# A change to a kernel

A Trainium2 kernel in raw Bass. Each change is traced through the code before it is run; then its result is given, and at the end why.

## The inputs

From the reference program:

~~~python
D_MODEL = 1024
BATCH = 1
SEQ = 512
DEPTH = 2
D_CONV = D_MODEL
CONV_WIDTH = 3
RET_HEADS = 4
RET_QK_DIM = 128
RET_V_DIM = 256
RET_QK = RET_HEADS * RET_QK_DIM
RET_V = RET_HEADS * RET_V_DIM
CHUNK = 128
ROPE_BASE = 10000.0
D_FF = 4 * D_MODEL
EPS = 1e-6
MAX_START = 1024
IN_SIZES = (D_CONV, D_CONV, D_CONV, RET_QK, RET_QK, RET_V, RET_V, D_MODEL, D_MODEL)
D_IN = 3 * D_CONV + 2 * RET_QK + 2 * RET_V + 2 * D_MODEL
DEPTH_2 = 1
MEM_LEN = 256
NSA_HEADS = 8
NSA_KV_HEADS = 2
NSA_HEAD_DIM = 64
NSA_REP = NSA_HEADS // NSA_KV_HEADS
CMP_BLOCK = 32
CMP_STRIDE = 16
SEL_BLOCK = 64
N_SELECT = 16
WINDOW = 512
Q_BLOCK = 128
NSA_WIDTH = NSA_HEADS * NSA_HEAD_DIM
KV_WIDTH = NSA_KV_HEADS * NSA_HEAD_DIM
GMLP_WIDTH = 256
GMLP_GROUPS = 4
GMLP_CHUNK = 128
CONV_WIDTH_2 = 256
CONV_TAPS = 31
MIX_WIDTH = NSA_WIDTH + GMLP_WIDTH + CONV_WIDTH_2
IN_WIDTH = sum(IN_SPLITS)
XATTN_HEADS = 4
XATTN_HEAD_DIM = D_MODEL // XATTN_HEADS
D_FF_2 = 2816
FFN_CONV_TAPS = 3
NEG_INF = -1e30
def setup_inputs(seed=0):
    out = dict(first_inputs(seed))
    for name, value in second_inputs(seed + 1).items():
        if name != "x":
            out[name + "_2"] = value
    return out
def setup_inputs(seed=0):
    import zlib
    import numpy as np
    out = dict(_drawn_inputs(seed))
    spreads = {}
    factors = {'ret_norm': 6.43,
     'mix_norm_g_2': 3.499,
     'gmlp_ln_g_2': 8.0,
     'gmlp_ln_b_2': 8.0,
     'gmlp_bs_2': 8.0,
     'conv_dw_b_2': 3.565,
     'conv_ln_g_2': 6.051,
     'conv_ln_b_2': 7.83,
     'mix_out_g_2': 3.609,
     'xattn_norm_g_2': 8.0,
     'mem_norm_g_2': 8.0,
     'ffn_norm_g_2': 4.938,
     'ffn_dw_b_2': 4.994,
     'final_norm_g_2': 2.913}
    for name, (base, spread) in spreads.items():
        noise = np.random.default_rng([zlib.crc32(name.encode()), seed]).standard_normal(out[name].shape)
        drawn = base * np.exp(spread * noise) if base else spread * noise
        out[name] = __import__('jax').numpy.asarray(drawn.astype(out[name].dtype))
    for name, factor in factors.items():
        out[name] = (out[name] * factor).astype(out[name].dtype)
    return out
~~~

## The kernel

This version passes the check below. Parts that the changes do not touch are left out, as marked.

~~~python
from contextlib import ExitStack
import numpy as np
import concourse.bass as bass
from concourse import mybir
F32 = mybir.dt.float32
F32R = mybir.dt.float32r
I32 = mybir.dt.int32
ALU = mybir.AluOpType
ACT = mybir.ActivationFunctionType
AX = mybir.AxisListType.X
P = 128
T = 512
D = 1024
KB = D // P
NC = T // P
LAYERS = 2
HEADS = 4
DV = 256
EPS = 1e-6
PANEL = KB * P
TWO_PI = 2 * np.pi
PI_1 = np.float32(6.28125)
PI_2 = np.float32(np.float64(TWO_PI) - np.float64(PI_1))
PI_3 = np.float32(np.float64(TWO_PI) - np.float64(PI_1) - np.float64(PI_2))
ROUND = np.float32(1.5 * 2 ** 23)
PI_UNDER = float(np.nextafter(np.float32(np.pi), np.float32(0)))
VV, QK, CC, CU, CB, G, GA, CONV, GB, RET, WO = 0, 8, 16, 24, 32, 40, 48, 56, 64, 72, 80
UP0, UP1, DN0, UP2, DN1, UP3, DN2, DN3 = 88, 96, 104, 112, 120, 128, 136, 144
UNITS = 152
LAYER_SPLITS = 72
LAYER_SRC = 48
W_IN_COL = {QK: 3 * D, VV: 4 * D, CC: D, CU: 2 * D, CB: 0, G: 5 * D, GA: 6 * D, GB: 7 * D}
U2 = LAYERS * UNITS
NSA_HEADS, NSA_KV, HD, REP = 8, 2, 64, 4
# ... lines 35 to 37 left out
MEM = 256
# ... lines 39 to 58 left out
U_END = FFN + 68
ITS = [(c, g) for c in range(NC) for g in range(NSA_KV)]
STEPS2 = [(it, b, c, g) for it, (c, g) in enumerate(ITS) for b in range(2)]
GM_STEP, CV_STEP, TAPS_IN_STEP = 3, 11, (3, 4, 5, 5)
PART_ORDER = [4, 5, 6, 7, 0, 1, 2, 3]
TINY = 1e-30
# ... lines 65 to 71 stand in the diff
V2_END = V2_PE + 2 * CMP_BLOCK
C2_LOADS = 16
NEG = -1e30
S_COLS = [T - P * j for j in range(NC)]
S_AT = [(0, 0), (1, 0), (2, 0), (1, S_COLS[1])]
P_AT = [sum(S_COLS[:j]) for j in range(NC)]
def layer_stack_kernel(nc, d, out):
    ctx = ExitStack()
    with ctx:
        def sb(name, shape, dt=F32):
            return ctx.enter_context(nc.sbuf_tensor(name, shape, dt))
        def sem(name):
            return ctx.enter_context(nc.semaphore(name))
        x = sb("x", [P, KB * T])
        raw = [sb(f"raw{i}", [P, KB, P]) for i in range(2)]
        wh = [sb(f"wh{i}", [P, KB, P], F32R) for i in range(4)]
        wl = [sb(f"wl{i}", [P, KB, P], F32R) for i in range(4)]
        with nc.sbuf_tensor("a_f32", [P, 2 * KB * T], F32) as a_f32:
            af = a_f32
        ah, al = sb("ah", [P, KB * T], F32R), sb("al", [P, KB * T], F32R)
# ... lines 92 to 97 left out
        d1, d2 = sb("d1", [P, KB * T]), sb("d2", [P, KB * T])
        with (nc.sbuf_tensor("decay_t", [P, HEADS * T], F32) as decay_t, nc.sbuf_tensor("cos_t", [P, T], F32) as cos_t,
              nc.sbuf_tensor("sin_t", [P, T], F32) as sin_t):
            decay, cos, sin = decay_t, cos_t, sin_t
        hp = [sb(f"hp{i}", [P, TAPS - 1 + T]) for i in range(2)]
        ln_rows = sb("ln_rows", [P, 2, DV])
        diag = sb("diag", [P, P])
        tril = sb("tril", [P, P])
        cmp_add, cmp_keep = sb("cmp_add", [P, NC, N_CMP]), sb("cmp_keep", [P, NC, N_CMP])
        k_cmp = [sb(f"k_cmp{g}", [P, N_CMP]) for g in range(NSA_KV)]
        v_cmp = sb("v_cmp", [N_CMP, NSA_KV, HD])
        cmp_hid = [sb(f"cmp_hid{i}", [P, N_CMP]) for i in range(2)]
        cmp_w2 = [sb(f"cmp_w2{i}", [P, HD]) for i in range(2)]
        gates = sb("gates", [P, NC, GATES])
        vectors2 = sb("vectors2", [P, V2_END])
        p_cmp = sb("p_cmp", [P, REP, N_CMP])
        row = sb("row", [P, 12, REP])
# ... lines 115 to 121 stand in the diff
        tmp2 = sb("tmp2", [P, T])
        ident = sb("ident", [P, P])
        mean_d = sb("mean_d", [P, P])
        mean_v = sb("mean_v", [P, P])
# ... lines 126 to 135 stand in the diff
        ffn_taps = vectors2[:, V2_FFN:V2_PE].rearrange("p (l k) -> p l k", k=2 * FB)
        cmp_pe = [vectors2[:, V2_PE + i * CMP_BLOCK:V2_PE + (i + 1) * CMP_BLOCK] for i in range(2)]
        acc2, rstd_x = d2[:, 5 * T:6 * T], d2[:, 4 * T:5 * T]
        acc, sq, rstd2 = d2[:, 0:T], d2[:, T:2 * T], d2[:, 2 * T:3 * T]
        cos_r, sin_r = d2[:, 3 * T:4 * T], d2[:, 4 * T:5 * T]
        p_dec = [d1[:, 1280 * i:1280 * (i + 1)] for i in range(2)]
        o_at = [(t[:, at:at + T], t[:, at + T:at + 2 * T]) for t, at in ((d2, 4 * T), (d2, 6 * T), (d1, 2560), (d1, 0))]
        o_sum = d1[:, 2560 + 2 * T:2560 + 3 * T]
        v_tok = cf[:, KB * T:2 * KB * T].rearrange("p (c v) -> p c v", c=NC)
        q_t = [cf[:, f * T:(f + 1) * T] for f in range(4)]
        k_att = [[cf[:, (4 + 2 * b + g) * T:(5 + 2 * b + g) * T] for g in range(2)] for b in range(2)]
        v_att = [cf[:, (8 + b) * T:(9 + b) * T].rearrange("p (c v) -> p c v", c=NC) for b in range(2)]
        cmp_in = [cf[:, (10 + i) * T:(11 + i) * T] for i in range(2)]
        v_ln = cf[:, 10 * T:12 * T].rearrange("p (c v) -> p c v", c=NC)
# ... lines 150 to 166 left out
        part_x = [tmp2[:], tmp[0][:]]
        mem_vt = cf[:, 10 * T:14 * T]
        xq_t = [d1[:, f * T:(f + 1) * T] for f in range(KB)]
        x_p = bf[:, 0:2 * T].rearrange("p (c m) -> p c m", c=NC)
        x_pt = d2[:, 2 * T:4 * T].rearrange("p (m q) -> p m q", m=2)
        unit_ps = [ctx.enter_context(nc.psum_tensor(f"unit_ps{i}", [P, T], F32)) for i in range(2)]
        aux = ctx.enter_context(nc.psum_tensor("aux", [P, 4, T], F32))
# ... lines 174 to 179 stand in the diff
        vec_in, const_in, pos_in = sem("vec_in"), sem("const_in"), sem("pos_in")
        ones_set = sem("ones_set")
        in_src, in_hi, in_lo = sem("in_src"), sem("in_hi"), sem("in_lo")
# ... lines 183 to 192 stand in the diff
        win_done, att_v, z_act, gate_tok = sem("win_done"), sem("att_v"), sem("z_act"), sem("gate_tok")
        z_tr, cmp_mm, cmp_gelu, cmp_out = sem("z_tr"), sem("cmp_mm"), sem("cmp_gelu"), sem("cmp_out")
        gm_tr, gm_var, gm_std, gm_ready, ws_ready, mix_mm, mixed = (sem("gm_tr"), sem("gm_var"), sem("gm_std"), sem("gm_ready"),
                                                             sem("ws_ready"), sem("mix_mm"), sem("mixed"))
        mem_sq, mem_rms, mem_scaled, mem_tr, mem_hi, mem_lo = (sem("mem_sq"), sem("mem_rms"), sem("mem_scaled"), sem("mem_tr"),
                                                               sem("mem_hi"), sem("mem_lo"))
        s_att, s_cmp, shift_att, shift_cmp = sem("s_att"), sem("s_cmp"), sem("shift_att"), sem("shift_cmp")
        exp_att, exp_cmp, p_ready, pc_ready = sem("exp_att"), sem("exp_cmp"), sem("p_ready"), sem("pc_ready")
        t_att, pt_ready, o_att, o_taken = sem("t_att"), sem("pt_ready"), sem("o_att"), sem("o_taken")
        cv_sum, cv_mean, cv_cen, cv_sq, cv_sqs, cv_var, cv_std, cv_n, cv_y = (sem(n) for n in (
            "cv_sum", "cv_mean", "cv_cen", "cv_sq", "cv_sqs", "cv_var", "cv_std", "cv_n", "cv_y"))
        part_src, part_sqd, part_sum, part_ms, part_std = (sem(n) for n in ("part_src", "part_sqd", "part_sum", "part_ms", "part_std"))
        src2 = sem("src2")
        mv_tr, mv_ready, gm_ms_out = sem("mv_tr"), sem("mv_ready"), sem("gm_ms_out")
        xs_mm, xs_shift, x_exp, xp_ready, xt_mm, xt_copy, xo_mm = (sem(n) for n in (
            "xs_mm", "xs_shift", "x_exp", "xp_ready", "xt_mm", "xt_copy", "xo_mm"))
        ffn_src, ffn_tap, ffn_pre, ffn_silu = sem("ffn_src"), sem("ffn_tap"), sem("ffn_pre"), sem("ffn_silu")
        gained, rstd_half, fin_x = sem("gained"), sem("rstd_half"), [sem(f"fin_x{i}") for i in range(2)]
        out_st = sem("out_st")
        dve_begun, pe_begun = sem("dve_begun"), sem("pe_begun")
        block = ctx.enter_context(nc.Block())
        def blk(t, f):
            return t[:, bass.ds(f * T, T)]
        def units(eng, n, body):
            with eng.Fori(0, n // 4) as i:
                for j in range(4):
                    body(i * 4 + j, j)
        @block.sync
# ... lines 221 to 227 stand in the diff
                        sp.wait_ge(w_lo, u + 1)
# ... lines 229 to 235 stand in the diff
                load(RET, w_sq["w_ret_out"], k_l, 0)
                load(WO, w_sq["w_o"], k_l, 0)
                for first, g in ((UP0, 0), (UP1, 1), (DN0, 0), (UP2, 2), (DN1, 1), (UP3, 3), (DN2, 2), (DN3, 3)):
                    if first in (UP0, UP1, UP2, UP3):
                        load(first, w_sq["w_up"], k_l, g * D)
                    else:
                        load(first, w_sq["w_down"], l * 4 * KB + g * KB, 0)
            sp.wait_ge(y_done, LAYERS * HEADS)
            sp.wait_ge(in_lo, LAYERS * LAYER_SPLITS)
            sp.dma_start(vectors2[:], d["vectors2"]).then_inc(vec2_in, 16)
            loads = []
            for i in range(2):
                for half in range(2):
                    lanes = slice(half * HD, half * HD + HD)
# ... lines 250 to 258 left out
            def load2(u, src, col, n_col=P, k0=0, n_k=KB):
                sp.wait_ge(w_lo, u + 1)
# ... lines 261 to 268 left out
            for f, col in enumerate(Z_COLS):
                load2(U2 + f, v2["w_in_2"], col)
                if f == 0:
                    sp.dma_start(mem_raw, d["mem"].rearrange("(c p) f -> p c f", p=P)).then_inc(mem_in, 16)
                for dst, src in loads[2 * f:2 * f + 2]:
                    sp.dma_start(dst, src).then_inc(c2_in, 16)
            for first, name in ((MK, "wk_2"), (MV, "wv_2"), (OUT, "w_out_2"), (XQ, "wq_2"), (XO, "wo_2")):
                load_units(first, KB, v2[name], 0)
            def load_pairs(u0, b0, n):
                with sp.Fori(0, n // 2) as i:
                    for j in range(4):
                        u = u0 + j
                        sp.wait_ge(w_lo, i * 4 + (u + 1))
                        sp.dma_start(raw[u % 2][:], v2["up_2"][:, :, bass.ds(i * (2 * P) + ((j % 2) * F2 + (b0 + j // 2) * P), P)]).then_inc(raw_in[u % 2], 16)
            def load_down(u0, b0, n):
                with sp.Fori(0, 2) as i:
                    for j in range(4):
                        u = u0 + j
                        sp.wait_ge(w_lo, i * 4 + (u + 1))
                        sp.dma_start(raw[u % 2][:, 0:n], v2["down_2"][:, b0:b0 + n, bass.ds(i * (4 * P) + j * P, P)]).then_inc(raw_in[u % 2], 16)
            load_pairs(UPG[0], *GROUPS[0])
            load_pairs(UPG[1], *GROUPS[1])
            load_down(DNG[0], *GROUPS[0])
            load_pairs(UPG[2], *GROUPS[2])
            load_down(DNG[1], *GROUPS[1])
            load_down(DNG[2], *GROUPS[2])
        @block.gpsimd
        def _(pool):
            pool.memset(eps[:, 0:1], EPS)
            pool.memset(eps[:, 1:2], EPS * EPS)
            pool.memset(mean_d[:], 1.0 / D)
            pool.memset(mean_n[:], 1.0 / (NSA_HEADS * HD))
            pool.memset(mean_v[:], 1.0 / DV).then_inc(ones_set, 1)
            pool.sem_inc(w_lo, 2)
            def body(u, j):
                pool.wait_ge(w_hi, u + 1)
                pool.tensor_tensor(wl[j][:], raw[j % 2][:], wh[j][:].bitcast(F32), ALU.subtract).then_inc(w_lo, 1)
            units(pool, U_END // 4 * 4, body)
            for u in range(U_END // 4 * 4, U_END):
                body(u, u % 4)
            pool.wait_ge(gained, KB)
            pool.wait_ge(rstd_half, 1)
            for k in range(KB):
                early = x[:, k * T:k * T + T // 2]
                pool.tensor_tensor(early, early, rstd[:, 0:T // 2], ALU.mult).then_inc(fin_x[0], 1)
        @block.scalar
# ... lines 315 to 327 stand in the diff
                act.activation(wh[j][:], raw[j % 2][:], ACT.Copy).then_inc(w_hi, 1)
# ... lines 329 to 343 stand in the diff
            act.wait_ge(ang_done, 1)
            act.activation(sin[:], sin[:], ACT.Sin).then_inc(trig_done, 1)
            act.activation(cos[:], cos[:], ACT.Sin).then_inc(trig_done, 1)
            act.wait_ge(ones_set, 1)
            def sqrt_ms(n, dst=rstd[:], src=stat_ps, bias=eps[:, 0:1]):
                act.wait_ge(ssq_mm, n)
                act.activation(dst, src, ACT.Sqrt, bias=bias).then_inc(std_done, 1)
            with act.Fori(0, LAYERS) as l:
                u0 = l * UNITS
                def ahead(first, f, j):
                    u = u0 + first + f
                    act.wait_ge(mm, u + 1)
                    split_w_in_loop(u, j)
                def split_w_in_loop(u, j):
                    act.wait_ge(raw_in[j % 2], (u - j % 2) * 8 + 16 * 3)
# ... lines 359 to 366 stand in the diff
                    act.activation(blk(d2, f), blk(d1, f), ACT.Copy, scale=conv_w[:, bass.ds(l * 3 + 2, 1), bass.ds(f, 1)].rearrange("p a b -> p (a b)")).then_inc(tap_done, 1)
                units(act, KB, conv_units)
                def hi_units(first, src0, dst, dst_from=None):
                    def body(f, j):
                        ahead(first, f, j)
                        act.wait_ge(in_src, l * LAYER_SRC + src0 + f + 1)
                        act.activation(blk(dst, f), tmp2[:], ACT.Copy).then_inc(in_hi, 1)
                    units(act, KB, body)
                hi_units(CB, 0, bh)
                for h in range(HEADS):
                    if h:
                        act.wait_ge(var_done, l * HEADS + h)
                        act.activation(o_sum, stat_ps, ACT.Sqrt, bias=eps[:, 0:1]).then_inc(o_std, 1)
                    for f in (2 * h, 2 * h + 1):
                        ahead(G, f, f % 4)
                        act.wait_ge(evac, u0 + G + f + 3)
                        act.activation(blk(d2, f), tmp[f % 2][:], ACT.Silu).then_inc(gate_done, 1)
                        if f % 2 == 0:
                            act.wait_ge(o_out, l * HEADS + h + 1)
# ... lines 386 to 388 left out
                act.wait_ge(var_done, l * HEADS + HEADS)
                act.activation(o_sum, stat_ps, ACT.Sqrt, bias=eps[:, 0:1]).then_inc(o_std, 1)
# ... lines 391 to 454 left out
            for i in range(2):
                act.wait_ge(cmp_mm, 2 * i + 2)
                for g in range(2):
                    lanes = slice(g * HD, g * HD + HD)
# ... lines 459 to 461 left out
            for k in range(KB):
                act.wait_ge(mem_tr, k // 2 + 1)
                act.activation(memh[:, k * MEM:(k + 1) * MEM], aux[:, k // 2, (k % 2) * MEM:(k % 2 + 1) * MEM], ACT.Copy,
                               scale=gains2[:, 3, k:k + 1]).then_inc(mem_hi, 1)
# ... lines 466 to 470 left out
            scale = HD ** -0.5
            exps, pts = [0], [0]
            def exp_head(k, h):
# ... lines 474 to 476 left out
                act.activation(p_att[b][:, h, 0:nk], aux[:, h, 0:nk], ACT.Exp, scale=scale, bias=row[:, 4 * b, h:h + 1],
                               accum_out=row[:, 4 * b + 1, h:h + 1]).then_inc(exp_att, 1)
# ... lines 479 to 573 left out
            def up_pairs(first, b0, n, dst):
                def tap(f, j):
                    return f
                with act.Fori(0, n // 2) as i:
                    for j in range(4):
# ... lines 579 to 589 left out
                        else:
                            act.wait_ge(ffn_src, i * 2 + (b0 + j // 2 + 1))
                            act.activation(blk(dst, i * 2 + j // 2), tmp2[:], ACT.Copy).then_inc(in_hi, 1)
# ... lines 593 to 597 left out
            def last_units(f, j):
                act.wait_ge(evac, f + (DNG[2] + 3))
                act.activation(sq, blk(x, f), ACT.Square).then_inc(sq_done, 1)
                act.wait_ge(sq_done, LAYERS * 16 + 3 * KB + f + 1)
                act.activation(blk(x, f), blk(x, f), ACT.Copy, scale=gains2[:, 5, f:f + 1]).then_inc(gained, 1)
# ... lines 603 to 605 left out
            sqrt_ms(LAYERS * 2 + 5)
        @block.vector
        def _(dve):
            step = [0]
            def done(ins):
                step[0] = step[0] + 1
                ins.then_inc(dve_step, 1)
# ... lines 613 to 662 stand in the diff
                step[0] = begun
                cnt = [0]
                def done_l(ins):
                    cnt[0] += 1
                    ins.then_inc(dve_step, 1)
                def wait_l():
                    dve.wait_ge(dve_step, l * STEPS + (base + cnt[0]))
                def loop(n, per, body):
                    with dve.Fori(0, n // 4) as i:
                        for j in range(4):
                            used = [0]
                            def step_done(ins):
                                used[0] += 1
                                ins.then_inc(dve_step, 1)
                            def step_wait(i=i, j=j, used=used):
                                dve.wait_ge(dve_step, l * STEPS + i * (4 * per) + (base + cnt[0] + j * per + used[0]))
                            body(i * 4 + j, j, step_done, step_wait)
                            assert used[0] == per, (used, per)
                    cnt[0] += n * per
                def unit_done(first, f):
                    dve.wait_ge(mm, u0 + first + f + 1)
                def norm_factor(n):
                    dve.wait_ge(std_done, n)
                    done_l(dve.reciprocal(rstd[:], rstd[:]))
# ... lines 687 to 712 stand in the diff
                    ps = unit_ps[j % 2]
                    unit_done(QK, f)
                    dve.wait_ge(qk_done, l * KB + f + 1)
                    dve.tensor_tensor(tmp[0][:], ps[:], cos_r, ALU.mult)
                    dve.tensor_tensor(tmp[1][0:64], ps[64:128], sin_r[64:128], ALU.mult)
                    dve.tensor_tensor(tmp[1][64:128], ps[0:64], sin_r[0:64], ALU.mult).then_inc(evac, 1)
                    dve.wait_ge(evac, u0 + QK + f + 3)
                    dve.tensor_tensor(blk(cf, f), tmp[0][:], tmp[1][:], ALU.add).then_inc(qk_done, 1)
                loop(KB, 0, rope)
                def c_units(f, j, step_done, step_wait):
                    unit_done(CC, f)
                    dve.tensor_tensor(blk(d1, f), unit_ps[j % 2][:], rstd2, ALU.mult).then_inc(evac, 1)
# ... lines 725 to 727 left out
                def u_units(f, j, step_done, step_wait):
                    unit_done(CU, f)
                    dve.tensor_tensor(blk(d1, f), unit_ps[j % 2][:], blk(d1, f), ALU.mult).then_inc(evac, 1)
                    dve.wait_ge(tap_done, l * KB + f + 1)
                    for shift, n in ((1, 1), (2, 0)):
# ... lines 733 to 735 left out
                        step_wait()
# ... lines 737 to 752 left out
                def decay_scores(h):
# ... lines 754 to 756 left out
                    for n in range(NC):
                        bank, col = S_AT[n]
                        ins = dve.tensor_tensor(p_dec[h % 2][:, P_AT[n]:P_AT[n] + S_COLS[n]], aux[:, bank, col:col + S_COLS[n]],
# ... lines 760 to 768 left out
                def head_norm(h):
# ... lines 770 to 779 left out
                    for n in range(2):
                        f = 2 * h + n
                        wait_l()
                        ins = dve.tensor_tensor(blk(d2, f), o_at[h][n], blk(d2, f), ALU.mult)
# ... lines 784 to 885 left out
            def copy(dst, src, s=dve_step):
                go()
                did(dve.tensor_copy(dst, src), s)
# ... lines 889 to 904 left out
            for i in range(2):
# ... lines 906 to 909 left out
                src = cmp_in[i]
                win_src = bass.AP(src.tensor, src.offset, [src.ap[0], [1, CMP_BLOCK], [CMP_STRIDE, N_CMP]])
                did(dve.tensor_tensor(cmp_win[i], win_src, cmp_pe[i].unsqueeze(2).broadcast_to([P, CMP_BLOCK, N_CMP]), ALU.add), win_done)
            def z_keys(f, b):
                z_done(f)
                for g in range(2):
                    src = slice(g * HD, g * HD + HD)
# ... lines 917 to 921 left out
            def taps():
                for n in range(TAPS):
                    for i in range(2):
                        src, w = hp[i][:, n:n + T], conv_taps[:, n, i:i + 1]
# ... lines 926 to 993 left out
            for k in range(KB):
                dve.wait_ge(mem_hi, k // 2 * 2 + 2)
                lanes = slice(k * MEM, (k + 1) * MEM)
# ... lines 997 to 1022 left out
            def mem_unit(f):
                dve.wait_ge(mm, MK + f + 1)
                src = unit_ps[0][:, (f % 2) * MEM:(f % 2 + 1) * MEM]
                copy((mem_k if f < KB else mem_vt)[:, f % KB * MEM:(f % KB + 1) * MEM], src, evac)
            scale = HD ** -0.5
# ... lines 1028 to 1289 left out
        def _(pe):
            def ssq(n, dst=stat_ps, src=acc):
                pe.wait_ge(ssq_src, n)
                pe.matmul(dst, mean_d[:], src, start=True, stop=True).then_inc(ssq_mm, 1)
            with pe.Fori(0, LAYERS) as l:
                u0 = l * UNITS
                def unit(first, f, j, x_hi, x_lo, ready=None):
                    u = u0 + first + f
                    pe.wait_ge(w_lo, u + 3)
                    pe.wait_ge(evac, u + 1)
                    for k in range(KB):
                        if ready is not None:
                            pe.wait_ge(in_lo, l * LAYER_SPLITS + (ready + k + 1))
                        for n, (w, v) in enumerate(((wh, x_hi), (wh, x_lo), (wl, x_hi))):
                            last = pe.matmul(unit_ps[j % 2][:], w[j][:, k], v[:, k * T:(k + 1) * T],
                                             start=(k == 0 and n == 0), stop=(k == KB - 1 and n == 2))
                    last.then_inc(mm, 1)
                def product(first, x_hi, x_lo, splits=None, n=KB):
                    units(pe, n, lambda f, j: unit(first, f, j, x_hi, x_lo, splits if j == 0 else None))
                def norm_product(n, first, x_hi, x_lo, splits):
                    unit(first, 0, 0, x_hi, x_lo, splits)
# ... lines 1311 to 1333 stand in the diff
                        pe.wait_ge(p_done, l * HEADS + h)
                    for n in range(NC):
                        bank, col = S_AT[n]
                        last = pe.matmul(aux[:, bank, col:col + S_COLS[n]], cf[:, (HEADS + h) * T + n * P:(HEADS + h) * T + (n + 1) * P],
                                         cf[:, h * T + n * P:(h + 1) * T], start=True, stop=True)
                    last.then_inc(s_done, 1)
                def values(h):
                    pe.wait_ge(p_done, l * HEADS + h + 1)
                    pe.wait_ge(v_centred, l * HEADS + h + 1)
                    if h:
                        pe.wait_ge(o_out, l * HEADS + h)
                    for b in range(2):
                        for n in range(NC):
                            col = h * DV + b * P
                            last = pe.matmul(o_ps[b][:, n * P:T], v_tok[:, n, col:col + P], p_dec[h % 2][:, P_AT[n]:P_AT[n] + S_COLS[n]],
                                             start=(n == 0), stop=(n == NC - 1))
                    last.then_inc(pv_done, 1)
                def head_var(h):
# ... lines 1352 to 1358 stand in the diff
                    if h + 1 < HEADS:
                        scores(h + 1)
                    values(h)
                    unit(G, 2 * h + 1, (2 * h + 1) % 4, ah, al)
                    head_var(h)
                product(GA, ah, al)
                product(CONV, bh, bl, 8)
                product(GB, ah, al)
                product(RET, bh, bl, 16)
                product(WO, ah, al, 24)
                norm_product(l * 2 + 2, UP0, bh, bl, 32)
                product(UP1, bh, bl)
                product(DN0, ah, al, 40)
                product(UP2, bh, bl)
# ... lines 1373 to 1377 left out
            def run(u, x_hi, x_lo, dst, n_k=KB, n=T, ready=None):
                pe.wait_ge(w_lo, u + 3)
# ... lines 1380 to 1408 left out
            def turn(dst, src):
# ... lines 1410 to 1435 left out
            for i in range(2):
                for g in range(2):
                    lanes = slice(g * HD, g * HD + HD)
# ... lines 1439 to 1444 left out
            for g in range(2):
                lanes = slice(g * HD, g * HD + HD)
# ... lines 1447 to 1451 left out
            for k in range(KB):
                for c in range(2):
                    col = (k % 2) * MEM + c * P
# ... lines 1455 to 1480 left out
            def query(c, g, r):
                lanes = slice((r % 2) * HD, (r % 2) * HD + HD)
                return lanes, q_t[2 * g + r // 2][lanes, c * P:(c + 1) * P]
            def att_scores(k):
                it, b, c, g = STEPS2[k]
                for r in range(REP):
                    lanes, q = query(c, g, r)
# ... lines 1488 to 1490 left out
            def compressed_scores(it):
                c, g = ITS[it]
                for r in range(REP):
                    lanes, q = query(c, g, r)
# ... lines 1495 to 1523 left out
            for g in range(4):
                lanes = slice((g % 2) * HD, (g % 2) * HD + HD)
# ... lines 1526 to 1562 left out
            for m in range(2):
                for half in range(2):
                    dst = aux[:, 1 + half] if m else o_ps[half]
                    for q in range(4):
                        col = (half * 4 + q) * MEM + m * P
# ... lines 1568 to 1624 left out
            pe.sem_inc(pe_begun, 1)
            loop_units(DNG[1], KB, bh, bl)
            pe.wait_ge(in_lo, IL + FB)
            pe.sem_inc(pe_begun, 1)
# ... lines 1629 to 1631 left out
        def _(sp):
            n_k = KB // 2
            x_out, o = x[:].rearrange("p (k t) -> p k t", k=KB), out.rearrange("(k p) t -> p k t", p=P)
            for k in range(0, KB, n_k):
                for half in (1, 0):
                    tokens = slice(half * T // 2, (half + 1) * T // 2)
                    sp.wait_ge(fin_x[half], k + n_k)
                    sp.dma_start(o[:, k:k + n_k, tokens], x_out[:, k:k + n_k, tokens]).then_inc(out_st, 16)
            sp.wait_ge(out_st, 16 * 4)
def shape_constants():
    half = P // 2
    freq = (10000.0 ** (-np.arange(half, dtype=np.float64) / half)).astype(np.float32)
    log_gamma = np.log1p(-np.exp2(-5.0 - np.arange(HEADS, dtype=np.float64)))
    rel = np.arange(T)[None, :] - np.arange(P)[:, None]
    dec = [np.where(rel >= 0, np.exp(g * np.maximum(rel, 0)), 0.0) * P ** -0.5 for g in log_gamma]
    i = np.arange(P)
    tril = i[:, None] >= i[None, :]
# ... lines 1649 to 1655 stand in the diff
        "diag": np.where(tril, 0.0, NEG).astype(np.float32),
        "cmp_add": np.where(seen, 0.0, NEG).astype(np.float32),
        "cmp_keep": seen.astype(np.float32),
    }
def kernel(x, positions, norm_mix, w_in, conv_w, w_conv_out, ret_norm, w_ret_out, w_o, norm_mlp, w_up, w_down, norm_final,
           mem_2, mix_norm_g_2, w_in_2, cmp_pe_2, cmp_w1_2, cmp_w2_2, gmlp_ln_g_2, gmlp_ln_b_2, gmlp_ws_2, gmlp_bs_2,
# ... lines 1662 to 1668 left out
    freq = constants.pop("inv_freq")
# ... lines 1670 to 1689 left out
        columns(conv_dw_w_2, conv_dw_b_2, conv_ln_g_2, conv_ln_b_2), columns(ffn_dw_w_2, ffn_dw_b_2), np.concatenate([pe, pe])], axis=1)
# ... lines 1691 to 1696 left out
~~~

## The check

Each version is built for the chip and then run in the instruction-level simulator with its race detector on. The run must end, and the outputs must be finite and agree with the reference within bounds. A version can fail by a data race, a semaphore race, a deadlock, NaN or inf, wrong values, a read of memory that it has not written, or a refusal by the build. The simulator fills memory that was never written with NaN and refuses most reads of bytes that still belong to an earlier tile.

## Change 1, to the kernel above

~~~diff
--- before.py
+++ after.py
@@ -65,7 +65,7 @@
 V1_GAINS2, V1_CONV = 0, 7 * KB
 V1_RET = V1_CONV + 3 * LAYERS * KB
 V1_FREQ = V1_RET + LAYERS * KB
-V1_GAINS = V1_FREQ + 1
+V1_GAINS = V1_FREQ + 5
 V1_END = V1_GAINS + 2 * LAYERS * KB
 V2_FFN = 2 * (TAPS + 3)
 V2_PE = V2_FFN + 2 * FB * (FFN_TAPS + 1)
@@ -115,7 +115,6 @@
         bn = sb("bn", [P, NC, 6])
         mv = sb("mv", [P, NC, 2])
         mem_ms = sb("mem_ms", [P, 2])
-        v_mean = sb("v_mean", [P, NC])
         one_row = sb("one_row", [1, HD])
         rstd = sb("rstd", [P, T])
         tmp = [sb(f"tmp{i}", [P, T]) for i in range(2)]
@@ -126,10 +125,12 @@
         mean_n = sb("mean_n", [P, P])
         vectors1 = sb("vectors1", [P, V1_END + 2 * KB])
         eps = sb("eps", [P, 2])
+        rstd_tok = sb("rstd_tok", [P, NC])
+        v_sum = sb("v_sum", [P, HEADS, NC])
         def columns(t, at, n):
             return t[:, at:at + n].rearrange("p (l k) -> p l k", k=KB)
         gains2, conv_w, ret_g = columns(vectors1, V1_GAINS2, 7 * KB), columns(vectors1, V1_CONV, 3 * LAYERS * KB), columns(vectors1, V1_RET, LAYERS * KB)
-        inv_freq = vectors1[:, V1_FREQ:V1_FREQ + 1]
+        inv_freq, inv_turn, turn, turn_pi, pi_under = (vectors1[:, V1_FREQ + i:V1_FREQ + i + 1] for i in range(5))
         gains = columns(vectors1, V1_GAINS, (2 * LAYERS + 1) * KB)
         gain_sq = vectors1[:, V1_END + KB:]
         conv_taps = vectors2[:, 0:V2_FFN].rearrange("p (l k) -> p l k", k=2)
@@ -174,6 +175,10 @@
         o_banks = ctx.enter_context(nc.psum_tensor("o_banks", [P, 2, T], F32))
         o_ps = [o_banks[:, i] for i in range(2)]
         stat_ps = aux[:, 3]
+        v_ps = [[o_ps[0], o_ps[1], unit_ps[0][:], unit_ps[1][:]], [aux[:, c] for c in range(NC)]]
+        ang = d2[:, 3 * T:4 * T]
+        def two_k(t):
+            return t[:].rearrange("p a b -> p (a b)").rearrange("p (k f) -> p k f", k=2)
         raw_in = [sem(f"raw_in{i}") for i in range(2)]
         w_hi, w_lo, mm, evac = sem("w_hi"), sem("w_lo"), sem("mm"), sem("evac")
         x_in = [sem(f"x_in{i}") for i in range(4)]
@@ -183,10 +188,10 @@
         sq_done, ssq_src, ssq_mm, std_done = sem("sq_done"), sem("ssq_src"), sem("ssq_mm"), sem("std_done")
         ang_done, trig_done = sem("ang_done"), sem("trig_done")
         dve_step = sem("dve_step")
-        qk_done, v_tr, v_done = sem("qk_done"), sem("v_tr"), sem("v_done")
+        qk_done, v_out, tok_done = sem("qk_done"), sem("v_out"), sem("tok_done")
         tap_done, gate_done = sem("tap_done"), sem("gate_done")
         s_done, p_done, pv_done, o_out = sem("s_done"), sem("p_done"), sem("pv_done"), sem("o_out")
-        v_mean_done, v_centred = sem("v_mean_done"), sem("v_centred")
+        v_centred = sem("v_centred")
         o_sq_sum = sem("o_sq_sum")
         o_sq, var_done, o_std, y_done = sem("o_sq"), sem("var_done"), sem("o_std"), sem("y_done")
         vec2_in, c2_in, mem_in = sem("vec2_in"), sem("c2_in"), sem("mem_in")
@@ -221,7 +226,19 @@
         def _(sp):
             w_in = d["w_in"].rearrange("l (k p) f -> p (l k) f", p=P)
             w_sq = {n: d[n].rearrange("l (k p) f -> p (l k) f", p=P) for n in ("w_conv_out", "w_ret_out", "w_o", "w_up", "w_down")}
-            with sp.Fori(0, LAYERS) as l:
+            x_src = d["x"].rearrange("(k p) t -> p k t", p=P)
+            x_dst = x[:].rearrange("p (k t) -> p k t", k=KB)
+            def load_x(i):
+                sp.dma_start(x_dst[:, 2 * i:2 * i + 2], x_src[:, 2 * i:2 * i + 2]).then_inc(x_in[i], 16)
+            for l in range(LAYERS):
+                for f in range(KB):
+                    if l or f > 1:
+                        sp.wait_ge(w_lo, l * UNITS + VV + f + 1)
+                    k, col = l * KB + f % 4 * 2, W_IN_COL[VV] + f // 4 * T
+                    sp.dma_start(two_k(raw[f % 2]), w_in[:, k:k + 2, col:col + T]).then_inc(raw_in[f % 2], 16)
+                    if l == 0 and f < 2:
+                        for i in ((1,), (2, 3))[f]:
+                            load_x(i)
                 def load(first, src, k0, col, n=KB):
                     def body(f, j):
                         u = l * UNITS + first + f
@@ -229,7 +246,7 @@
                         sp.dma_start(raw[j % 2][:], src[:, bass.ds(k0, KB), bass.ds(f * P + col, P)]).then_inc(raw_in[j % 2], 16)
                     units(sp, n, body)
                 k_l = l * KB
-                for first, col, n in ((VV, W_IN_COL[VV], 8), (QK, W_IN_COL[QK], 8), (CC, W_IN_COL[CC], 16), (CB, W_IN_COL[CB], 8), (G, W_IN_COL[G], 16)):
+                for first, col, n in ((QK, W_IN_COL[QK], 8), (CC, W_IN_COL[CC], 16), (CB, W_IN_COL[CB], 8), (G, W_IN_COL[G], 16)):
                     load(first, w_in, k_l, col, n)
                 load(CONV, w_sq["w_conv_out"], k_l, 0)
                 load(GB, w_in, k_l, W_IN_COL[GB])
@@ -315,13 +332,9 @@
         def _(act):
             x_src = d["x"].rearrange("(k p) t -> p k t", p=P)
             x_dst = x[:].rearrange("p (k t) -> p k t", k=KB)
-            def load_x(i):
-                act.dma_start(x_dst[:, 2 * i:2 * i + 2], x_src[:, 2 * i:2 * i + 2]).then_inc(x_in[i], 16)
             act.dma_start(vectors1[:, 0:V1_END], d["vectors1"]).then_inc(vec_in, 16)
+            act.dma_start(x_dst[:, 0:2], x_src[:, 0:2]).then_inc(x_in[0], 16)
             act.dma_start(tmp2[:].bitcast(I32), d["positions"].to_broadcast([P, T])).then_inc(pos_in, 16)
-            load_x(0)
-            for i in range(1, KB // 2):
-                load_x(i)
             act.sem_inc(gate_done, 2)
             def split_w(u, j):
                 act.wait_ge(raw_in[j % 2], 16 * 1 + (u - j % 2) * 8)
@@ -329,15 +342,25 @@
             def split_norm(src, g, k):
                 act.activation(blk(ah if g[0] == "a" else bh, k), src, ACT.Copy, scale=g[1]).then_inc(in_hi, 1)
                 act.activation(sq, src, ACT.Square).then_inc(sq_done, 1)
-            split_w(0, 0)
-            act.wait_ge(vec_in, 16)
-            for k in range(KB):
+            def first_split(k):
                 act.wait_ge(x_in[k // 2], 16)
                 act.activation(blk(ah, k), blk(x, k), ACT.Copy, scale=gains[:, 0, k:k + 1]).then_inc(in_hi, 1)
+            def first_square(k):
                 act.activation(blk(d1, k), blk(x, k), ACT.Square).then_inc(sq_done, 1)
-                if k == 3:
-                    split_w(1, 1)
+            act.wait_ge(vec_in, 16)
+            first_split(0)
+            first_split(1)
+            split_w(0, 0)
+            first_split(2)
+            first_split(3)
+            split_w(1, 1)
+            for k in range(4, KB):
+                first_split(k)
+            for k in range(4):
+                first_square(k)
             split_w(2, 2)
+            for k in range(4, KB):
+                first_square(k)
             split_w(3, 3)
             for name, tile in (("ident", ident), ("decay", decay)):
                 act.dma_start(tile[:], d[name]).then_inc(const_in, 16)
@@ -359,8 +382,20 @@
                     act.activation(wh[j][:], raw[j % 2][:], ACT.Copy).then_inc(w_hi, 1)
                 def only_ahead(first, n=KB):
                     units(act, n, lambda f, j: ahead(first, f, j))
-                sqrt_ms(l * 2 + 1)
-                only_ahead(VV, 24)
+                def take_v(g):
+                    for h in (2 * g, 2 * g + 1):
+                        for c in range(NC):
+                            act.activation(v_tok[:, c, h * DV:(h + 1) * DV], v_ps[g][c][:, (h % 2) * DV:(h % 2 + 1) * DV], ACT.Copy,
+                                           scale=rstd_tok[:, c:c + 1], accum_out=v_sum[:, h, c:c + 1]).then_inc(v_out, 1)
+                for f in range(KB):
+                    ahead(VV, f, f % 4)
+                    if f == 2:
+                        sqrt_ms(l * 2 + 1)
+                    elif f == 3:
+                        act.wait_ge(tok_done, l + 1)
+                        take_v(0)
+                take_v(1)
+                only_ahead(QK, 16)
                 def conv_units(f, j):
                     ahead(CU, f, j)
                     act.wait_ge(evac, u0 + CU + f + 3)
@@ -613,50 +648,50 @@
             def wait_step():
                 dve.wait_ge(dve_step, step[0])
             dve.sem_inc(evac, 2)
-            dve.sem_inc(v_done, 2)
             dve.sem_inc(qk_done, 1)
-            dve.wait_ge(vec_in, 16)
-            dve.wait_ge(ones_set, 1)
-            done(dve.tensor_tensor(gains[:, 2 * LAYERS], gains2[:, 0], gains2[:, 6], ALU.mult))
-            done(dve.tensor_tensor(gain_sq, gains2[:, 6], gains2[:, 6], ALU.mult))
-            dve.wait_ge(pos_in, 16)
-            done(dve.tensor_copy(tmp[0][:], tmp2[:].bitcast(I32)))
-            wait_step()
-            done(dve.tensor_scalar(tmp[1][:], tmp[0][:], inv_freq, None, ALU.mult))
-            for dst, turn in ((sin, 0.0), (cos, 0.25)):
-                wait_step()
-                done(dve.tensor_scalar(tmp2[:], tmp[1][:], float(np.float32(1 / TWO_PI)), turn, ALU.mult, ALU.add))
-                wait_step()
-                done(dve.tensor_scalar(tmp2[:], tmp2[:], float(ROUND), None, ALU.add))
-                wait_step()
-                done(dve.tensor_scalar(tmp2[:], tmp2[:], float(-ROUND), None, ALU.add))
-                src = tmp[1]
-                for part in (PI_1, PI_2, PI_3):
-                    wait_step()
-                    done(dve.scalar_tensor_tensor(out=dst[:], in0=tmp2[:], scalar=float(-part), in1=src[:], op0=ALU.mult, op1=ALU.add))
-                    src = dst
-                wait_step()
-                done(dve.tensor_scalar(dst[:], dst[:], turn * TWO_PI, PI_UNDER, ALU.add, ALU.min))
-                wait_step()
-                ins = dve.tensor_scalar(dst[:], dst[:], -PI_UNDER, None, ALU.max)
-                if turn:
-                    ins.then_inc(ang_done, 1)
-                else:
-                    done(ins)
-            for k in range(KB):
+            def first_lo(k):
                 dve.wait_ge(in_hi, k + 1)
                 dve.scalar_tensor_tensor(out=blk(al, k), in0=blk(x, k), scalar=gains[:, 0, k:k + 1], in1=blk(ah, k).bitcast(F32),
                                          op0=ALU.mult, op1=ALU.subtract).then_inc(in_lo, 1)
+            def angle(dst, src, s0, s1, op0, op1=None):
+                wait_step()
+                done(dve.tensor_scalar(dst, src, s0, s1, op0, op1) if op1 else dve.tensor_scalar(dst, src, s0, None, op0))
+            first_lo(0)
+            first_lo(1)
+            dve.wait_ge(ones_set, 1)
+            dve.wait_ge(pos_in, 16)
+            done(dve.tensor_copy(tmp[0][:], tmp2[:].bitcast(I32)))
+            angle(tmp[1][:], tmp[0][:], inv_freq, None, ALU.mult)
+            angle(tmp2[:], tmp[1][:], inv_turn, turn, ALU.mult, ALU.add)
+            angle(tmp2[:], tmp2[:], float(ROUND), None, ALU.add)
+            angle(tmp2[:], tmp2[:], float(-ROUND), None, ALU.add)
+            first_lo(2)
+            first_lo(3)
+            src = tmp[1][:]
+            for n_pi in (PI_1, PI_2, PI_3):
+                wait_step()
+                done(dve.scalar_tensor_tensor(out=ang, in0=tmp2[:], scalar=float(-n_pi), in1=src, op0=ALU.mult, op1=ALU.add))
+                src = ang
+            angle(ang, ang, turn_pi, pi_under, ALU.add, ALU.min)
+            for k in range(4, KB):
+                first_lo(k)
+            for dst, half in ((sin, slice(0, HD)), (cos, slice(HD, P))):
+                for lanes in (slice(0, HD), slice(HD, P)):
+                    angle(dst[lanes], ang[half], -PI_UNDER, None, ALU.max)
+            wait_step()
+            dve.sem_inc(ang_done, 1)
             for k in range(1, KB):
                 dve.wait_ge(sq_done, k + 1)
                 wait_step()
                 done(dve.tensor_tensor(acc, acc if k > 1 else blk(d1, 0), blk(d1, k), ALU.add))
             wait_step()
             dve.sem_inc(ssq_src, 1)
+            done(dve.tensor_tensor(gains[:, 2 * LAYERS], gains2[:, 0], gains2[:, 6], ALU.mult))
+            done(dve.tensor_tensor(gain_sq, gains2[:, 6], gains2[:, 6], ALU.mult))
             dve.wait_ge(trig_done, 2)
             done(dve.tensor_scalar(sin[64:128], sin[64:128], -1.0, None, ALU.mult))
             base = step[0]
-            STEPS = 61
+            STEPS = 66
             with dve.Fori(0, LAYERS) as l:
                 u0 = l * UNITS
                 begun = l * STEPS + base
@@ -687,26 +722,21 @@
                     wait_l()
                     dve.sem_inc(dve_begun, 1)
                 norm_factor(l * 2 + 1)
-                def v_units(f, j, step_done, step_wait):
-                    unit_done(VV, f)
-                    dve.wait_ge(qk_done, l * KB + 1)
-                    dve.tensor_tensor(tmp[j % 2][:], unit_ps[j % 2][:], rstd[:], ALU.mult).then_inc(evac, 1)
-                    dve.wait_ge(v_tr, l * KB + f + 1)
-                    dve.tensor_copy(v_tok[:, :, bass.ds(f * P, P)], aux[:, j % 2].rearrange("p (c v) -> p c v", c=NC)).then_inc(v_done, 1)
-                    if j % 2:
-                        head = v_tok[:, :, bass.ds(f * P + (-P), DV)]
-                        dve.wait_ge(v_done, l * KB + f + 3)
-                        dve.tensor_reduce(v_mean[:], head, AX, ALU.add).then_inc(v_mean_done, 1)
-                        dve.wait_ge(v_mean_done, l * KB + f)
-                        dve.tensor_scalar(v_mean[:], v_mean[:], -1.0 / DV, None, ALU.mult).then_inc(v_mean_done, 1)
-                        dve.wait_ge(v_mean_done, l * KB + f + 1)
-                        dve.tensor_tensor(head, head, v_mean[:].unsqueeze(2).broadcast_to([P, NC, DV]), ALU.add).then_inc(v_centred, 1)
-                for f in range(KB):
-                    v_units(f, f % 4, None, None)
-                    if f == 3:
-                        done_l(dve.tensor_tensor(cos_r, cos[:], rstd[:], ALU.mult))
-                        done_l(dve.tensor_tensor(sin_r, sin[:], rstd[:], ALU.mult))
-                        done_l(dve.tensor_tensor(rstd2, rstd[:], rstd[:], ALU.mult))
+                dve.sem_inc(evac, KB)
+                dve.wait_ge(const_in, 16 * 2)
+                by_tok = tmp[0][:].rearrange("p (c t) -> p c t", c=NC)
+                done_l(dve.tensor_tensor(by_tok, rstd[:].rearrange("p (c t) -> p c t", c=NC), ident[:].unsqueeze(1).broadcast_to([P, NC, P]), ALU.mult))
+                wait_l()
+                dve.tensor_reduce(rstd_tok[:], by_tok, AX, ALU.add).then_inc(tok_done, 1)
+                done_l(dve.tensor_tensor(cos_r, cos[:], rstd[:], ALU.mult))
+                done_l(dve.tensor_tensor(sin_r, sin[:], rstd[:], ALU.mult))
+                done_l(dve.tensor_tensor(rstd2, rstd[:], rstd[:], ALU.mult))
+                for h in range(HEADS):
+                    head = v_tok[:, :, h * DV:(h + 1) * DV]
+                    dve.wait_ge(v_out, l * 16 + (h + 1) * NC)
+                    done_l(dve.tensor_scalar(v_sum[:, h], v_sum[:, h], -1.0 / DV, None, ALU.mult))
+                    wait_l()
+                    dve.tensor_tensor(head, head, v_sum[:, h].unsqueeze(2).broadcast_to([P, NC, DV]), ALU.add).then_inc(v_centred, 1)
                 wait_l()
                 dve.sem_inc(dve_begun, 1)
                 def rope(f, j, step_done, step_wait):
@@ -1311,23 +1341,35 @@
                     ssq(n)
                     for f in range(1, KB):
                         unit(first, f, f % 4, x_hi, x_lo)
-                def v_transposes(f, j):
-                    pe.wait_ge(evac, u0 + VV + f + 3)
-                    pe.wait_ge(v_done, l * KB + f + 1)
-                    pe.wait_ge(const_in, 16 * 2)
-                    for c in range(NC):
-                        last = pe.transpose(aux[:, j % 2, c * P:(c + 1) * P], tmp[j % 2][:, c * P:(c + 1) * P], ident[:])
-                    last.then_inc(v_tr, 1)
-                for f in range(KB):
-                    unit(VV, f, f % 4, ah, al, None if f else 0)
-                    if f == 0:
-                        ssq(l * 2 + 1)
-                    else:
-                        v_transposes(f - 1, (f - 1) % 4)
-                for f in range(KB):
-                    unit(QK, f, f % 4, ah, al)
-                    if f == 0:
-                        v_transposes(KB - 1, 3)
+                def v_unit(f):
+                    u, j, group = u0 + VV + f, f % 4, f // 4
+                    pe.wait_ge(w_hi, u + 1)
+                    k0 = f % 4 * 2
+                    for w, v in ((wh, ah), (wh, al), (wl, ah)):
+                        if w is wl:
+                            pe.wait_ge(w_lo, u + 3)
+                        for k in range(2):
+                            if v is al and group == 0:
+                                pe.wait_ge(in_lo, l * LAYER_SPLITS + (k0 + k + 1))
+                            elif v is ah and w is wh and group == 0:
+                                pe.wait_ge(in_hi, l * LAYER_SPLITS + (k0 + k + 1))
+                            for c in range(NC):
+                                if f == 0 and k == 0 and c == 2 and w is wh and v is ah:
+                                    pe.wait_ge(evac, u0 + 2)
+                                at = (k0 + k) * T + c * P
+                                last = pe.matmul(v_ps[group][c], v[:, at:at + P], two_k(w[j])[:, k], start=(k0 + k == 0 and w is wh and v is ah),
+                                                 stop=(k0 + k == KB - 1 and w is wl))
+                    last.then_inc(mm, 1)
+                for f in range(3):
+                    v_unit(f)
+                ssq(l * 2 + 1)
+                v_unit(3)
+                pe.wait_ge(std_done, l * 2 + 1)
+                for f in range(4, KB):
+                    v_unit(f)
+                pe.wait_ge(v_out, l * 16 + 8)
+                pe.sem_inc(pe_begun, 1)
+                product(QK, ah, al)
                 product(CC, ah, al, n=24)
                 def scores(h):
                     if h:
@@ -1352,7 +1394,7 @@
                     pe.wait_ge(o_sq_sum, l * HEADS + h + 1)
                     pe.matmul(stat_ps, mean_v[:], tmp2[:], start=True, stop=True).then_inc(var_done, 1)
                 pe.wait_ge(qk_done, l * KB + KB + 1)
-                pe.wait_ge(v_done, l * KB + KB + 2)
+                pe.wait_ge(v_out, l * 16 + 16)
                 scores(0)
                 for h in range(HEADS):
                     unit(G, 2 * h, 2 * h % 4, ah, al)
@@ -1649,7 +1691,8 @@
     t = i[:, None, None] + P * np.arange(NC)[None, :, None]
     seen = np.arange(N_CMP)[None, None, :] * CMP_STRIDE + CMP_BLOCK - 1 <= t
     return {
-        "inv_freq": np.concatenate([freq, freq])[:, None].copy(),
+        "inv_freq": np.stack([np.concatenate([freq, freq]), np.full(P, 1 / TWO_PI), np.repeat([0.0, 0.25], half),
+                              np.repeat([0.0, 0.25 * TWO_PI], half), np.full(P, PI_UNDER)], axis=1).astype(np.float32),
         "ident": np.eye(P, dtype=np.float32),
         "decay": np.concatenate(dec, axis=1).astype(np.float32),
         "tril": tril.astype(np.float32),
~~~

### Trace

1. Hunks in order.
- `V1_GAINS = V1_FREQ + 5` moves the gains by four columns.
- `v_mean` goes; `rstd_tok` [P,4] and `v_sum` [P,4,4] come after `eps`.
- `inv_freq` becomes five columns, `turn` and `pi_under` among them.
- `v_ps`, `ang` (d2 block 3) and `two_k` are new.
- Semaphores: `v_tr`, `v_done`, `v_mean_done` go; `v_out`, `tok_done` come.
- SP uses a Python layer loop, loads VV as two k-blocks by 512 columns, and loads x parts 1 to 3.
- ACT reorders its prologue and evacuates V through `take_v`.
- DVE rewrites the angles, adds `first_lo`, extracts rstd by token, and sets STEPS to 66.
- PE gets `v_unit`; `scores(0)` waits on `v_out`.
- The host constant has five columns.

2. Space. `v_mean` gave back 16 B; `rstd_tok`, `v_sum` and four columns of `vectors1` take 16+64+16, so growth is 80 B. Lines 92-97 are left out, so the total cannot be formed. `decay_t`, `cos_t` and `sin_t` are released and their 12288 B reused from `hp` on. Could `rstd` slide under `sin_t`? `v_mean`, live in the layers of the passing code, stood before `one_row`. `one_row` now takes that place and `rstd` stands 256 B above it. The new tensors come later still. No overlap follows.

3. Weight layout. `two_k(raw[f % 2])` is [P,2,512], which is 1024 elements, the size of [P,8,128]. For f=0: k-blocks 0,1, columns 4D..4D+512. f=3: blocks 6,7. f=4: blocks 0,1, columns +512. f=7: blocks 6,7. The ACT copy and pool subtraction are elementwise, so the layout survives into wh and wl. SP waits `w_lo >= u+1`: `w_lo` starts at 2, so f=2 needs 3, meaning unit 0 is finished. Layer 1 f=0 needs 153, meaning unit 150 is finished, the last user of raw[0].

4. `v_unit` and its banks. Group 0 is o_ps[0], o_ps[1], unit_ps[0], unit_ps[1]; group 1 is aux 0..3, one bank per token chunk. `start` is true only at block 0 with hi, once per bank, and `stop` at block 7 with wl. The Trainium skill's PSUM page makes a first-matmul flag clear the whole bank; here each bank holds one open group, so nothing is cleared midway. `ssq` between f=2 and f=3 writes aux 3, outside group 0. Does v_unit(4) then overwrite aux 3 before ACT reads it? `pe.wait_ge(std_done, l * 2 + 1)` stands in between.

5. unit_ps at layer start. `pe.wait_ge(evac, u0 + 2)` before the first c=2 matmul: evac starts at 2, so u0+2 means every earlier unit was evacuated. DVE's later `sem_inc(evac, KB)` follows `std_done`, hence follows this wait. QK unit 0 needs evac u0+9, and the value is u0+10. That alone would not protect ACT's reads, but `pe.wait_ge(v_out, l * 16 + 8)` precedes `product(QK...)`, and the 8 increments are take_v(0). Unit 2 needs u0+11, given by rope 0. Rope's `u0 + QK + f + 3` is u0+11 at f=0, which agrees.

6. wh/wl reuse. v_unit waits `w_hi >= u+1` before hi and `w_lo >= u+3` before wl. `mm` rises on the last wl matmul. ACT's `ahead` waits mm u+1 before writing wh[j] for u+4; by then pool has read wh and PE has read wl.

7. Input splits. Group 0 waits `in_hi` and `in_lo` at k0+k+1: f=0 needs 1,2; f=3 needs 7,8. Layer 1 adds 72. Printed offsets 0,8,...,64 show 72 `in_lo` increments per layer; that `in_hi` keeps the same count rests partly on omitted lines, and each printed hi body increments once per block. Group 1 rereads completed blocks.

8. Could the engines block each other? ACT: splits 0..3 before the loop need only raw, x, `vec_in` and pool. ahead(0..2) need mm 1..3, then sqrt needs `ssq_mm`, which PE issues after v_unit(2). ahead(3) needs mm 4; v_unit(3) needs only w_hi 4, already made. `tok_done` needs DVE after std and `const_in` 32, issued by ACT before its loop. v_unit(4..7) use splits already made by ahead(0..3). take_v(1) comes after mm 8. DVE waits for v_out 16 before rope, while PE may stop after QK units 0 and 1; ACT's take_v(1) does not need rope. ACT then runs QK and CC, 16 units, and `conv_units` takes CU: the old 24 less VV. No cycle.

9. DVE layer part. Does `by_tok` read rstd before the reciprocal lands? The `wait_l()` and `dve.sem_inc(dve_begun, 1)` at the head of that hunk are indented as the tail of `norm_factor`, so it waits. `by_tok` is followed by `wait_l()` before the reduce. ident picks rstd[c*128+p], since mean_d makes all partitions equal. Rope writes tmp[0] later; DVE has waited on v_out, which depends on `tok_done`, so the reduce has ended. New counted steps: 1 for `by_tok`, 4 for `v_sum`; 61+5=66.

10. take_v. Head h=2g or 2g+1 takes columns (h%2)*256 of chunk c: right heads. `accum_out` sums the scaled values; DVE multiplies by -1/256 after v_out (h+1)*4, waits, and adds. Sixteen increments per layer fit `l * 16`. In layer 1 ACT overwrites v_tok and v_sum after mm, and PE's `values` had waited v_centred. `scores(0)` overwrites aux after v_out 16. ACT takes a PSUM source, an SBUF scale and an SBUF accumulator, all reachable.

11. Angles. Lanes 0-63 carry turn 0, lanes 64-127 turn 0.25; frequencies repeat by half. `sin` takes ang[0:64] into both halves, `cos` ang[64:128]. Each `angle` call and each `scalar_tensor_tensor` on `ang` waits on `dve_step`. Both pointer scalars are fp32, so they share one dtype, as the Vector page requires of two in one instruction. `if op1` takes the enum member as true, the ordinary case. The final `wait_step()` precedes `sem_inc(ang_done, 1)`. cos_r later overwrites ang after these steps.

12. Removed waits. DVE no longer waits `vec_in`; `first_lo` waits `in_hi`, and ACT waited `vec_in` before it. PE's `const_in` wait is gone; DVE's wait reaches PE through tok_done and v_out. `ones_set` is still waited before `ssq_src`, covering mean_d. The gain products precede `base`, so `wait_l` covers them.

13. Names. `turn` as a PE function is local to PE. Whether omitted DVE lines assign `turn` or `ang` is unseen. The `vectors1` assembly is also omitted; five host columns match the +5 offset.

14. Weighing. Nothing printed leads to a failure. The riskiest access is QK's write into unit_ps while ACT still drains V there, closed by `pe.wait_ge(v_out, l * 16 + 8)`; next is aux 3, closed by the `std_done` wait. The remaining doubt sits in omitted lines. The forecast is that this version passes.

Verdict before the run: it passes the check (chance of passing: 82 in 100).

### Result

The version passed the check. It also gave the right result on a Trainium2 chip.

## Why change 1 passed

A near version failed with a data race:

~~~text
RaceCondition: Serialization hazard (Pool instruction with Q7 core 4 writing SBUF partitions 64-79 then Pool instruction with Q7 core 0 writing SBUF partitions 64-79): the earlier instruction is Pool instruction #7 and engine Pool is only synchronized with Pool instructions through #4 when the current instruction issues; two Q7 cores both reading, or both writing, the same 16 SBUF partitions at the same time can corrupt data and hang the Pool engine (seen on trn2 hardware). Make the Pool engine wait for the earlier instruction's completion before it issues the current one.
Earlier instruction:
I-2318 :  PL Memset out=[dt.float32@eps_set+2:[[6, 128], [1, 1]]] mode=Const constant=1042479491 
[cut]
~~~

From that version to this one:

~~~diff
--- before.py
+++ after.py
@@ -66,5 +66,5 @@
 V1_RET = V1_CONV + 3 * LAYERS * KB
 V1_FREQ = V1_RET + LAYERS * KB
-V1_GAINS = V1_FREQ + 1
+V1_GAINS = V1_FREQ + 5
 V1_END = V1_GAINS + 2 * LAYERS * KB
 V2_FFN = 2 * (TAPS + 3)
@@ -125,5 +125,5 @@
         mean_n = sb("mean_n", [P, P])
         vectors1 = sb("vectors1", [P, V1_END + 2 * KB])
-        eps = sb("eps", [P, 6])
+        eps = sb("eps", [P, 2])
         rstd_tok = sb("rstd_tok", [P, NC])
         v_sum = sb("v_sum", [P, HEADS, NC])
@@ -131,5 +131,5 @@
             return t[:, at:at + n].rearrange("p (l k) -> p l k", k=KB)
         gains2, conv_w, ret_g = columns(vectors1, V1_GAINS2, 7 * KB), columns(vectors1, V1_CONV, 3 * LAYERS * KB), columns(vectors1, V1_RET, LAYERS * KB)
-        inv_freq = vectors1[:, V1_FREQ:V1_FREQ + 1]
+        inv_freq, inv_turn, turn, turn_pi, pi_under = (vectors1[:, V1_FREQ + i:V1_FREQ + i + 1] for i in range(5))
         gains = columns(vectors1, V1_GAINS, (2 * LAYERS + 1) * KB)
         gain_sq = vectors1[:, V1_END + KB:]
@@ -314,9 +314,4 @@
             pool.memset(eps[:, 0:1], EPS)
             pool.memset(eps[:, 1:2], EPS * EPS)
-            pool.memset(eps[:, 2:3], float(np.float32(1 / TWO_PI)))
-            for half, turn in ((slice(0, HD), 0.0), (slice(HD, P), 0.25)):
-                pool.memset(eps[half, 3:4], turn)
-                pool.memset(eps[half, 4:5], turn * TWO_PI)
-            pool.memset(eps[:, 5:6], PI_UNDER)
             pool.memset(mean_d[:], 1.0 / D)
             pool.memset(mean_n[:], 1.0 / (NSA_HEADS * HD))
@@ -668,5 +663,5 @@
             done(dve.tensor_copy(tmp[0][:], tmp2[:].bitcast(I32)))
             angle(tmp[1][:], tmp[0][:], inv_freq, None, ALU.mult)
-            angle(tmp2[:], tmp[1][:], eps[:, 2:3], eps[:, 3:4], ALU.mult, ALU.add)
+            angle(tmp2[:], tmp[1][:], inv_turn, turn, ALU.mult, ALU.add)
             angle(tmp2[:], tmp2[:], float(ROUND), None, ALU.add)
             angle(tmp2[:], tmp2[:], float(-ROUND), None, ALU.add)
@@ -678,5 +673,5 @@
                 done(dve.scalar_tensor_tensor(out=ang, in0=tmp2[:], scalar=float(-n_pi), in1=src, op0=ALU.mult, op1=ALU.add))
                 src = ang
-            angle(ang, ang, eps[:, 4:5], eps[:, 5:6], ALU.add, ALU.min)
+            angle(ang, ang, turn_pi, pi_under, ALU.add, ALU.min)
             for k in range(4, KB):
                 first_lo(k)
@@ -1697,5 +1692,6 @@
     seen = np.arange(N_CMP)[None, None, :] * CMP_STRIDE + CMP_BLOCK - 1 <= t
     return {
-        "inv_freq": np.concatenate([freq, freq])[:, None].copy(),
+        "inv_freq": np.stack([np.concatenate([freq, freq]), np.full(P, 1 / TWO_PI), np.repeat([0.0, 0.25], half),
+                              np.repeat([0.0, 0.25 * TWO_PI], half), np.full(P, PI_UNDER)], axis=1).astype(np.float32),
         "ident": np.eye(P, dtype=np.float32),
         "decay": np.concatenate(dec, axis=1).astype(np.float32),
~~~

Rule, from the message: two Q7 cores must not both write the same 16 SBUF partitions at once, so Pool must first wait for the earlier instruction. Cores are counted from the operand's start partition.

Change 1 needs constants that differ between lanes 0-63 and 64-127: turn 0.0 and 0.25. The near version made them on Pool. `pool.memset(eps[:, 2:3], float(np.float32(1 / TWO_PI)))` starts at partition 0, so core 4 writes partitions 64-79. The memsets on `eps[half, 3:4]` and `eps[half, 4:5]` with `slice(HD, P)` start at 64, so core 0 writes 64-79. No wait stands between. The message names the first, I-2318, by `eps_set+2`, row step 6 and constant 1042479491, the bits of 1/(2π). The later one is cut; likely it is `eps[half, 3:4]` at start 64.

The passing version has no such memset. `np.repeat([0.0, 0.25], half)` and its neighbours build the columns on the host. `V1_FREQ + 5` makes room, one load of `vectors1` brings them, and the `angle` calls read `inv_turn`, `turn`, `turn_pi` and `pi_under`. The printed Pool operands then all start at partition 0, so each core keeps its own 16 partitions.

Inside the layers, V's banks are kept from QK by `pe.wait_ge(v_out, l * 16 + 8)`. Removing that line was not run.

The trace in hindsight. Steps 4, 5 and 9 carry the forecast: banks, the V drain and the 61+5=66 count all recount. No step looked at Pool start partitions, the place where the near version broke.

Step 7 is false in "Printed offsets 0,8,...,64": the printed ones stop at 40 (0, 8, 16, 24, 32, 40), and 72 is printed only as `LAYER_SPLITS = 72`. Step 8 is false in "v_unit(3) needs only w_hi 4": it also waits `in_hi` and `in_lo` up to 8 in layer 0, and `w_lo` 6. No cycle follows from those.

Steps 2, 7 and 13 left space, the `in_hi` count, omitted assignments and the `vectors1` assembly open. The pass, and the right result reported on a chip, settle these for this version.

To carry over. When a change needs constants that differ by partition half, check the start partition of every Pool compute operand against its unwaited Pool neighbours: a start of 64 after a start of 0 whose operand reaches past partition 63 puts two Q7 cores on the same 16 partitions, which they must not both read or both write at once.
